# A change to a kernel

A Trainium2 kernel in Tile for eight cores. Each change is traced through the code before it is run; then its result is given, and at the end why.

## The inputs

From the reference program:

~~~python
D_MODEL = 2048
BATCH = 1
SEQ = 256
DEPTH = 1
CHUNK = 64
LEFT_CHUNKS = 8
BAND = (LEFT_CHUNKS + 1) * CHUNK
MEM_LEN = 256
A_HEADS = 16
A_HEAD_DIM = 64
A_WIDTH = A_HEADS * A_HEAD_DIM
MAX_REL = 128
B_HEADS = 16
QK_NOPE = 128
QK_ROPE = 64
V_HEAD = 128
Q_LORA = 512
KV_LORA = 512
ROPE_THETA = 10000.0
B_WIDTH = B_HEADS * V_HEAD
Q_BLOCK = 128
X_HEADS = 4
X_HEAD_DIM = D_MODEL // X_HEADS
D_FF = 5504
N_BRANCH = 2
IN_SPLITS = (A_WIDTH, 2 * A_WIDTH, 3 * A_WIDTH, 3 * A_WIDTH + Q_LORA,
             3 * A_WIDTH + Q_LORA + KV_LORA + QK_ROPE)
IN_COLS = 3 * A_WIDTH + Q_LORA + KV_LORA + QK_ROPE + N_BRANCH * D_MODEL
ALPHA = (2.0 * DEPTH) ** 0.25
BETA = (8.0 * DEPTH) ** -0.25
LN_EPS = 1e-5
RMS_EPS = 1e-6
NEG_INF = -1e30
kernel_name = 'hybrid_chunked_mla_macaron_deepnorm'
~~~

The reference program's inputs, by name, type and shape, before any split over the cores:

~~~text
x: bfloat16 [1, 256, 2048]
mem: bfloat16 [1, 256, 2048]
ffn1_w_in: bfloat16 [1, 2048, 11008]
ffn1_w_out: bfloat16 [1, 5504, 2048]
ln_ffn1_g: bfloat16 [1, 2048]
ln_ffn1_b: bfloat16 [1, 2048]
w_in: bfloat16 [1, 2048, 8256]
gate_bias: bfloat16 [1, 4096]
rel_bias: bfloat16 [1, 16, 257]
q_a_norm: bfloat16 [1, 512]
w_q_b: bfloat16 [1, 512, 3072]
kv_a_norm: bfloat16 [1, 512]
w_kv_b: bfloat16 [1, 512, 4096]
w_o_a: bfloat16 [1, 1024, 2048]
w_o_b: bfloat16 [1, 2048, 2048]
w_out: bfloat16 [1, 2048, 2048]
ln_mix_g: bfloat16 [1, 2048]
ln_mix_b: bfloat16 [1, 2048]
mem_ln_g: bfloat16 [1, 2048]
mem_ln_b: bfloat16 [1, 2048]
w_xq: bfloat16 [1, 2048, 2048]
w_xkv: bfloat16 [1, 2048, 4096]
w_xo: bfloat16 [1, 2048, 2048]
ln_x_g: bfloat16 [1, 2048]
ln_x_b: bfloat16 [1, 2048]
ffn2_w_in: bfloat16 [1, 2048, 11008]
ffn2_w_out: bfloat16 [1, 5504, 2048]
ln_ffn2_g: bfloat16 [1, 2048]
ln_ffn2_b: bfloat16 [1, 2048]
~~~

## The kernel

This version passes the check below. Parts that the changes do not touch are left out, as marked.

~~~python
import numpy as np
import concourse.bass as bass
from concourse import mybir
BF = mybir.dt.bfloat16
F32 = mybir.dt.float32
F16 = mybir.dt.float16
I32 = mybir.dt.int32
ACT = mybir.ActivationFunctionType
ALU = mybir.AluOpType
AX = mybir.AxisListType
GROUPS = [list(range(8))]
ALL = ("core_a", "core_b", "hbm")
PAIRS = ("core_a", "core_b")
ALPHA = float(2.0 ** 0.25)
NEG = -1e30
D = 2048
def input_shard_spec():
    return {
        "ffn1_w_out": (None, ALL, None),
        "ffn2_w_out": (None, ALL, None),
        "rel_bias": (None, ALL, None),
        "w_q_b": (None, None, ALL),
# ... lines 23 to 30 left out
def _tables():
    inv = 1.0 / (10000.0 ** (np.arange(0, 64, 2, dtype=np.float32) / 64))
    ang = np.arange(256, dtype=np.float32)[:, None] * inv[None, :]
    cos, sin = np.cos(ang), np.sin(ang)
    rope = np.concatenate([cos, cos, -sin, sin], axis=1).astype(np.float32)
    p = np.arange(128)
    ident = np.eye(128, dtype=np.float32)
    flip = ident[::-1].copy()
    blk = (p[:, None] % 16 == p[None, :] % 16).astype(np.float32) / D
    return rope, np.concatenate([ident, flip, blk], axis=1)
def kernel(tc, ins, outs):
# ... lines 42 to 48 left out
    window = []
    done = {}
    now = [0.0]
    dclk = [1.0]
    def arrive(key):
        done[key] = dclk[0] + 2.0
    def ld(dst, src):
        inst = sp.dma_start(out=dst, in_=src)
        size = float(np.prod(dst.shape)) * (2 if dst.shape[-1] >= 256 or dst.shape[-1] == 48 else 3.66)
        limit, total = (3.2e6 if len(window) < 24 else 1.15e6), size
        for earlier, amount in reversed(window):
            total += amount
            if total > limit:
                tc.add_manual_dep(
                    inst.ins,
                    earlier.ins.name,
                    mybir.DependencyInfo(mybir.DependencyClass.Sync, mybir.DependencyReason.DATA),
                    reason="load window",
                )
                break
        window.append((inst, size))
        dclk[0] = max(dclk[0], now[0]) + size / 330e3
        return inst
    with (
# ... lines 73 to 76 left out
        tc.sbuf_pool(name="tmp1", bufs=1) as t1p,
        tc.psum_pool(name="acc", bufs=6) as pacc,
        tc.psum_pool(name="tps", bufs=2) as ptp,
        tc.tile_pool(name="dr", bufs=1, space=bass.MemoryType.DRAM) as drp,
    ):
        rs_rx = [rx.tile([128, 8, 258], F16, name=f"rs_rx{h}") for h in range(2)]
        h_all = [rx.tile([128, 8, 16, 16], F16, name=f"h_all{h}") for h in range(2)]
        lat_all = rs_rx
        o_all = [rx.tile([128, 8, 384], F16, name=f"o_all{h}") for h in range(2)]
        m_all = rx.tile([128, 8, 512], F16, name="m_all")
        f_rx = [m_all[:].rearrange("p a b -> p (a b)")[:, bass.ts(h, D)] for h in range(2)]
        h_lo = [o_all[h][:, :, 0:256] for h in range(2)]
        shared = [t[:] for t in (*rs_rx, *h_all, *o_all, m_all)]
        const_f = cp.tile([128, 384], F32, name="const_f")
        act.dma_start(out=const_f[:], in_=const_d[:, :])
        ident = cp.tile([128, 128], BF, name="ident")
        flip = cp.tile([128, 128], BF, name="flip")
        dve.tensor_copy(ident[:], const_f[:, 0:128])
        identh = cp.tile([128, 128], F16, name="identh")
# ... lines 96 to 99 left out
        xh = wp.tile([128, 2, D], BF, name="xh", tag="s8a")
        w1 = ins["ffn1_w_in"][0].rearrange("(k p) n -> p k n", p=128)
        w2 = ins["ffn2_w_in"][0].rearrange("(k p) n -> p k n", p=128)
        def ffn_in_tile(name, c, w, step=4):
            t = wp.tile([128, 4, 1392], BF, name=f"{name}{c}", tag=f"fi{c}")
            for kk in range(0, 4, step):
                ts = slice(kk, kk + step)
                ks = slice(4 * c + kk, 4 * c + kk + step)
                ld(t[:, ts, 0:704], w[:, ks, bass.ds(pid * 688, 704)])
                ld(t[:, ts, 704:752], w[:, ks, bass.ds(pid * 688 + 6144, 48)])
                ld(t[:, ts, 752:1392], w[:, ks, bass.ds(pid * 688 + 5504, 640)])
            return t
        def small(dst, src):
            dclk[0] += 0.25
            sp.dma_start(out=dst, in_=src)
        own_x = cp.tile([128, 2, 256], BF, name="own_x")
        own_m = cp.tile([128, 2, 256], BF, name="own_m")
        ln_gb = {}
        def load_gb(nm):
            t = cp.tile([128, 2, 256], BF, name=f"gb_{nm}")
            for i, c in enumerate(("g", "b")):
                v = ins[f"{nm}_{c}"][0]
                small(t[:, i, :], bass.AP(v.tensor, v.offset, [[256, 8], [0, 16], [1, 256]]))
            ln_gb[nm] = t
        gain_d = drp.tile([1024], BF, name="gain_d")
        lgb = cp.tile([128, 1], BF, name="lgb")
        lg = cp.tile([128, 1], F32, name="lg")
        gbias = cp.tile([128, 4], BF, name="gbias")
        gbh = cp.tile([128, 4], F32, name="gbh")
        ext = drp.tile([2, 384], BF, name="ext")
        rel = ins["rel_bias"][0]
        rel_s = cp.tile([2, 384], BF, name="rel_s")
        rel_f = cp.tile([2, 1], F32, name="rel_f")
        hank = cp.tile([128, 2, 2, 128], BF, name="hank")
        rope_t = cp.tile([128, 2, 128], F32, name="rope_t")
        def small0():
            for g in range(2):
                small(own_m[:, g, :], ins["mem"][0][bass.ts(g, 16), :].rearrange("t (c f) -> c t f", c=8))
            load_gb("mem_ln")
            arrive("small")
        def small1():
            small(rel_s[:, 0:257], rel[:, :])
            small(gain_d[0:512], ins["q_a_norm"][0])
            small(gain_d[512:1024], ins["kv_a_norm"][0])
            for i in range(2):
                small(
                    gbias[:, 2 * i : 2 * i + 2],
                    ins["gate_bias"][0][bass.ds(pid * 256 + 2048 * i, 256)].rearrange("(m p) -> p m", p=128),
                )
        def small2():
            for h in range(2):
                small(
                    own_x[:, h, :],
                    x[bass.ds(pid * 16 + 128 * h, 16), :].rearrange("t (c f) -> c t f", c=8),
                )
            small(lgb[:], gain_d[bass.ds(pid * 128, 128)].rearrange("(p o) -> p o", o=1))
            load_gb("ln_ffn1")
            dve.tensor_copy(lg[:], lgb[:])
            dve.tensor_scalar(gbh[:], gbias[:], 0.5, None, ALU.mult)
            dve.tensor_copy(rel_f[:], rel_s[:, 256:257])
            dve.tensor_scalar(rel_s[:, 257:384], rel_s[:, 129:256], 0.0, rel_f[:, 0:1], ALU.mult, ALU.add)
        def small3():
            small(ext[:], rel_s[:])
            load_gb("ln_mix")
        def small4():
            small(rope_t[:], rope_d[:, :].rearrange("(h p) f -> p h f", p=128))
            load_gb("ln_x")
            for hd in range(2):
                for far in range(2):
                    e = ext[hd : hd + 1, 0:128]
                    small(hank[:, hd, far, :], bass.AP(e.tensor, e.offset + 1 + 128 * far, [[1, 128], [1, 128]]))
            load_gb("ln_ffn2")
        w1i = []
        for c in range(4):
            for h in range(2):
                ld(xh[:, h, bass.ts(c, 512)], x[bass.ts(h, 128), bass.ts(c, 512)])
            w1i.append(ffn_in_tile("f1i", c, w1, 4 if c in (1, 2) else 2))
            arrive(f"w1i{c}")
            (small0, small1, small2, small3)[c]()
        def up_slice(m):
            return slice(752 + 128 * m, 880 + 128 * m)
        fo_rem = cp.tile([128, D], BF, name="fo_rem")
        pool_e.memset(fo_rem[:], 0.0)
        def ffn_out_tiles(name):
            w = ins[name][0]
            tiles = []
            ld(fo_rem[0:48, :], w[640:688, :])
            for k in range(5):
                t = wp.tile([128, D], BF, name=f"{name}{k}", tag=f"fo{k}")
                ld(t[:], w[bass.ts(k, 128), :])
                tiles.append(t)
            return tiles + [fo_rem]
# ... lines 192 to 194 left out
        maskh = cp.tile([128, 128], BF, name="maskh")
        pool_e.memset(maskh[:], 0.0)
        pool_e.memset(maskh[0:64, 0:64], NEG)
        ones = cp.tile([128, 1], F32, name="ones")
        pool_e.memset(ones[:], 1.0)
        kaz, qaT, vaz, kpz, zg = [], [], [], [], []
        for h in range(2):
            t = cp.tile([128, 2, 128], F16, name=f"kaz{h}")
            pool_e.memset(t[:], 0.0)
            kaz.append(t)
            t = cp.tile([128, 2, 128], F16, name=f"vaz{h}")
            pool_e.memset(t[:], 0.0)
            vaz.append(t)
            qaT.append(cp.tile([128, 128], F16, name=f"qaT{h}"))
            kpz.append(cp.tile([128, 2, 128], F16, name=f"kpz{h}"))
            zg.append(cp.tile([128, 4, 128], F16, name=f"zg{h}"))
        def newton_rsqrt16(v, n, tag):
            y = tp.tile([128, n], F32, name="nw_y", tag=f"nw_y{tag}")
            dve.tensor_scalar(y[:].bitcast(I32), v.bitcast(I32), -0.5, 1597463007.0, ALU.mult, ALU.add)
            for off in (-3.0, -12.0):
                a = tp.tile([128, n], F32, name="nw_a", tag=f"nw_a{tag}")
                if n == 1:
                    dve.scalar_tensor_tensor(a[:], y[:], v, y[:], ALU.mult, ALU.mult)
                else:
                    dve.tensor_tensor(a[:], y[:], y[:], ALU.mult)
                    dve.tensor_tensor(a[:], a[:], v, ALU.mult)
                y2 = tp.tile([128, n], F32, name="nw_y", tag=f"nw_y{tag}")
# ... lines 222 to 224 left out
        def scale_gain(nm):
            g = ln_gb[nm][:, 0, :]
            act.activation(g, g, ACT.Copy, scale=0.0625)
        def ln_core(tag, t, st, gb, dst, lo=None):
            junk = t1p.tile([128, 256], BF, name="ln_junk")
            act.activation(junk[:], t, ACT.Square, accum_out=st[:, 1:2])
            yield 0, 2.4, 0
            ps = ptp.tile([128, 2], F32, name="ln_ps", tag="tp")
            pe.matmul(ps[:], blk, st[:], start=True, stop=True)
            mv = t1p.tile([128, 2], F32, name="ln_mv", tag=f"ln_mv{tag}")
            dve.tensor_copy(mv[:], ps[:])
            nv = t1p.tile([128, 1], F32, name="ln_nv", tag=f"ln_nv{tag}")
            dve.scalar_tensor_tensor(nv[:], mv[:, 0:1], mv[:, 0:1], mv[:, 1:2], ALU.mult, ALU.subtract)
            v = t1p.tile([128, 1], F32, name="ln_v", tag=f"ln_v{tag}")
            dve.tensor_scalar(v[:], nv[:], -1.0, 1e-5, ALU.mult, ALU.add)
            u = t1p.tile([128, 256], F32, name="ln_u", tag=f"ln_u{tag}")
# ... lines 241 to 244 left out
            if lo is None:
                dve.scalar_tensor_tensor(dst, u[:], y[:], gb[:, 1, :], ALU.mult, ALU.add)
            else:
                dve.scalar_tensor_tensor(u[:], u[:], y[:], gb[:, 1, :], ALU.mult, ALU.add)
                dve.tensor_copy(dst, u[:])
                dve.tensor_tensor(lo, u[:], dst, ALU.subtract)
            yield 0, 0.6 if lo is None else 1.2, 0
            return u
        def transpose_rows(dst, src):
            ps = ptp.tile([128, 2, 128], F16, name="tr_ps", tag="tp")
            for s in range(2):
                pe.transpose(ps[:, s, :], src[:, bass.ts(s, 128)], identh[:])
            for s in range(2):
                dve.tensor_copy(
                    dst.rearrange("f t (c s) -> f s c t", s=2)[:, s],
                    ps[:, s, :].rearrange("f (c t) -> f c t", t=16),
                )
# ... lines 262 to 265 left out
        ):
            sems = list(cc.sems)
            def gather(dst, src, pat="R p f -> S p R f", **sizes):
                sem = sems.pop()
                inc = cc.remote_dma_broadcast_einops(dst, src, remote_sem=sem, repeat=pat, **(dict(sizes=sizes) if sizes else {}))
                cc.wait_inc(sem, inc, acquire=[dst])
                return sent(np.prod(src.shape) / 32768)
            def scatter(dst, src):
                sem = sems.pop()
                inc = cc.remote_dma_broadcast_einops(
                    dst, src, remote_sem=sem,
                    rearrange="R (S p) (c f) -> S (c p) R f", sizes=dict(p=16, c=8),
                )
                cc.wait_inc(sem, inc, acquire=[dst])
                return sent(1.0)
            def sent(size):
                wait = min(max(dclk[0] - now[0], 0.0), 2.0)
                dclk[0] = max(dclk[0], now[0]) + 1.46 * size
                return 0.9 + 0.5 * wait + 1.46 * size
            tasks = []
            def spawn(gen, rank=1):
                tasks.append([rank, now[0], gen, None])
            def run():
                while tasks:
                    live = []
                    for i, (rank, ready, _, need) in enumerate(tasks):
                        if need is not None:
                            if need not in done:
                                continue
                            ready = max(ready, done[need])
                        live.append((max(ready, now[0]), rank, i))
                    assert live, [t[3] for t in tasks]
                    when, _, i = min(live)
                    now[0] = when
                    task = tasks[i]
                    try:
# ... lines 302 to 305 left out
                    if isinstance(got, str):
                        task[3] = got
                    else:
                        now[0] += got[0]
                        task[0], task[1], task[3] = got[2], now[0] + got[1], None
            def hlo(hf, k):
                return h_lo[hf].rearrange("p r (t k) -> p r t k", k=16)[:, :, :, k]
            def hk(hf, k):
                return h_all[hf][:].rearrange("p r t k -> p (r t) k")[:, :, k]
            KO = (5, 0, 1, 2, 3, 4)
            KF = (*range(8, 16), *range(8))
            resid = [cp.tile([128, 256], F32, name=f"resid{h}") for h in range(2)]
            def swiglu(dst, g_ps, u_ps, rows, n):
                th = tp.tile([128, n], F16, name="sw_th", tag="sw_th")
                act.activation(th[0:rows, :], g_ps, ACT.Tanh, scale=0.5)
                s = tp.tile([128, n], F32, name="sw_s", tag="sw_s")
                dve.scalar_tensor_tensor(s[0:rows, :], th[0:rows, :], 1.0, g_ps, ALU.add, ALU.mult)
                dve.tensor_tensor(dst, s[0:rows, :], u_ps, ALU.mult)
            aT = cp.tile([128, 6, 256], F16, name="aT")
            pool_e.memset(aT[:, 5, :], 0.0)
            def row_out(hf, lhs, wts, rank):
                part = tp.tile([128, D], F16, name="part")
                n = len(lhs)
                for c in range(4):
                    ps = pacc.tile([128, 512], F32, name="ro_ps", tag="acc")
                    for k in range(n):
                        pe.matmul(ps[:], lhs[k], wts[k][:, bass.ts(c, 512)], start=(k == 0), stop=(k == n - 1))
                    act.copy(part[:, bass.ts(c, 512)], ps[:])
                    yield n * 0.263, 0, rank
                yield 0, scatter(rs_rx[hf][:, :, 0:256], part[:]), 0
            def row_out_early(hf, lhs, wts):
                part = tp.tile([128, D], F16, name="part")
                pss = [pacc.tile([128, 512], F32, name="ro_ps", tag="acc") for _ in range(4)]
                n = len(lhs)
                for k in range(n):
                    for c in range(4):
                        pe.matmul(pss[c][:], lhs[k], wts[k][:, bass.ts(c, 512)], start=(k == 0), stop=(k == n - 1))
                    yield 1.05, 0, 0.9
                for c in range(4):
                    if c % 2:
                        dve.tensor_copy(part[:, bass.ts(c, 512)], pss[c][:])
                    else:
                        act.copy(part[:, bass.ts(c, 512)], pss[c][:])
                yield 0, scatter(rs_rx[hf][:, :, 0:256], part[:]) + 0.6, 0
            def ln_stage(hf, scale, gb, last=False, split=False):
                rs = rs_rx[hf][:, :, 0:256]
                s1 = t1p.tile([128, 4, 256], F16, name="s1")
                dve.tensor_tensor(s1[:], rs[:, 0:4, :], rs[:, 4:8, :], ALU.add)
                s2 = t1p.tile([128, 2, 256], F16, name="s2")
                dve.tensor_tensor(s2[:], s1[:, 0:2, :], s1[:, 2:4, :], ALU.add)
                s3 = t1p.tile([128, 256], F16, name="s3")
                dve.tensor_tensor(s3[:], s2[:, 0, :], s2[:, 1, :], ALU.add)
                t = t1p.tile([128, 256], F32, name="ln_t", tag=f"ln_t{hf}")
                st = tp.tile([128, 2], F32, name="ln_st")
                dve.scalar_tensor_tensor(t[:], s3[:], scale, resid[hf][:], ALU.mult, ALU.add, accum_out=st[:, 0:1])
                hb = t1p.tile([128, 256], BF if last else F16, name="ln_hb", tag=f"ln_hb{hf}")
                lo = tp.tile([128, 256], F16, name="ln_lo") if split else None
                xn = yield from ln_core(hf, t[:], st, gb, hb[:], lo[:] if split else None)
                if last:
                    gather(f_rx[hf], hb[:].bitcast(F16), "R (c p) f -> S (R p) (c f)", c=8)
                    return
                hT = tp.tile([128, 16, 16], F16, name="ln_hT")
                transpose_rows(hT[:], hb[:])
                lat = gather(h_all[hf][:].rearrange("p r t k -> p r (t k)"), hT[:].rearrange("p t k -> p (t k)"))
                r = resid[hf]
                if split:
                    lT = tp.tile([128, 16, 16], F16, name="ln_lT")
                    transpose_rows(lT[:], lo[:])
                    gather(h_lo[hf], lT[:].rearrange("p t k -> p (t k)"))
                    act.activation(r[:], xn[:], ACT.Copy, scale=ALPHA)
                else:
                    act.activation(r[:], hb[:], ACT.Copy, scale=ALPHA)
                done.setdefault(f"ln1_{hf}", now[0])
                yield 0.2, lat + 0.2, 0.9 + 0.1 * hf
            mT = cp.tile([128, 2, 16, 16], F16, name="mT")
            kxT = cp.tile([128, 4, 256], F16, name="kxT")
            vx = cp.tile([128, 2, 256], F16, name="vx")
            m_v = m_all[:].rearrange("p r (t k) -> p (r t) k", k=16)
            def mem_norm():
                yield "small"
                scale_gain("mem_ln")
                for g in range(2):
                    t = t1p.tile([128, 256], F32, name="ln_t", tag="ln_t0")
                    st = tp.tile([128, 2], F32, name="ln_st")
                    act.activation(t[:], own_m[:, g, :], ACT.Copy, accum_out=st[:, 0:1])
                    hb = t1p.tile([128, 256], F16, name="ln_hb", tag="ln_hb0")
                    yield from ln_core(0, t[:], st, ln_gb["mem_ln"], hb[:])
                    transpose_rows(mT[:, g], hb[:])
                for h in range(2):
                    act.activation(resid[h][:], own_x[:, h, :], ACT.Copy, scale=ALPHA)
                yield "oa0"
                lat = gather(m_all[:], mT[:].rearrange("p g t k -> p (g t k)"))
                yield 0, lat, 3.5
                done["mem"] = now[0]
            def mem_kv():
                yield "mem"
                yield "wv"
                for g in range(2):
                    ps = pacc.tile([128, 256], F32, name="vx_ps", tag="acc")
                    for k in range(16):
                        pe.matmul(ps[:], m_v[:, bass.ts(g, 128), k], W["wv"][:, k, :], start=(k == 0), stop=(k == 15))
                        if k % 4 == 3:
                            yield 0.53, 0, 1.25
                    act.copy(vx[:, g, :], ps[:])
                done["vx"] = now[0]
                yield "wk"
                for m in range(4):
                    ps = pacc.tile([128, 256], F32, name="kx_ps", tag="acc")
                    for k in range(16):
                        pe.matmul(ps[:], W["wk"][k // 8][:, k % 8, bass.ts(m, 128)], m_v[:, :, k], start=(k == 0), stop=(k == 15))
                        if k % 4 == 3:
                            yield 0.53, 0, 1.25
                    act.copy(kxT[:, m, :], ps[:])
                done["kx"] = now[0]
            xT = wp.tile([128, 16, 256], BF, name="xT", tag="s8b")
            wi = ins["w_in"][0].rearrange("(k p) n -> p k n", p=128)
            W = {}
            def ffn1():
                accs = [pacc.tile([128, 2, 256], F32, name=f"f1_{m}", tag="acc") for m in range(6)]
                def turn(c):
                    ps = ptp.tile([128, 4, 256], BF, name="xt_ps", tag="tp")
                    for kk in range(4):
                        for h in range(2):
                            pe.transpose(ps[:, kk, bass.ts(h, 128)], xh[:, h, bass.ts(4 * c + kk, 128)], ident[:])
                    act.copy(xT[:, 4 * c : 4 * c + 2, :], ps[:, 0:2])
                    dve.tensor_copy(xT[:, 4 * c + 2 : 4 * c + 4, :], ps[:, 2:4])
                turn(0)
                for c in range(4):
                    w = w1i[c]
                    yield f"w1i{c}"
                    def mm(kk, m):
                        k = 4 * c + kk
                        st, sp_ = (k == 0), (k == 15)
                        if m < 5:
                            pe.matmul(accs[m][:, 0, :], w[:, kk, bass.ts(m, 128)], xT[:, k, :], start=st, stop=sp_, skip_group_check=True)
                            pe.matmul(accs[m][:, 1, :], w[:, kk, up_slice(m)], xT[:, k, :], start=False, stop=sp_, skip_group_check=True)
                        else:
                            pe.matmul(accs[m][0:112, 0, :], w[:, kk, 640:752], xT[:, k, :], start=st, stop=sp_)
                    if c < 3:
# ... lines 445 to 450 left out
                        if c == 2:
                            load_vlk()
                            small4()
                            load_qk()
                    else:
                        for kk in range(2):
                            for m in range(6):
                                mm(kk, m)
                            yield 1.45, 0, 1
                        for m in (5, 0, 1, 2, 3, 4):
                            for kk in range(2, 4):
                                mm(kk, m)
                            if m < 5:
                                swiglu(aT[:, m, :], accs[m][:, 0, :], accs[m][:, 1, :], 128, 256)
                            else:
                                swiglu(aT[0:48, 5, :], accs[5][0:48, 0, :], accs[5][64:112, 0, :], 48, 256)
                            yield 0.53, 0, 1
                done["f1in"] = now[0]
                spawn(half(0), 1)
                spawn(half(1), 2)
            def load_wv():
                W["wv"] = wv = wp.tile([128, 16, 256], BF, name="wv", tag="s8a")
                for q in range(2):
                    ld(wv[:, bass.ts(q, 8), :], xkv[:, bass.ts(q, 8), bass.ds(pid * 256 + 2048, 256)])
                arrive("wv")
            def load_vlk():
                W["vlk"] = w_vlk = wp.tile([128, 16, 320], BF, name="w_vlk", tag="fi0")
                for q in range(2):
                    ks = bass.ts(q, 8)
                    ld(w_vlk[:, ks, 0:128], wi[:, ks, bass.ds(pid * 128 + 3072, 128)])
                arrive("lat")
                for q in range(2):
                    ks = bass.ts(q, 8)
                    ld(w_vlk[:, ks, 128:192], wi[:, ks, 4096:4160])
                    ld(w_vlk[:, ks, 192:320], wi[:, ks, bass.ds(pid * 128 + 2048, 128)])
                arrive("vlk")
            def load_qk():
                W["qk"] = w_qk = wp.tile([128, 16, 256], BF, name="w_qk", tag="fi1")
                for i in range(2):
                    for q in range(2):
                        ks = bass.ts(q, 8)
                        ld(w_qk[:, ks, bass.ts(i, 128)], wi[:, ks, bass.ds(pid * 128 + 1024 * i, 128)])
                arrive("qk")
            def load_gate(i):
                t = wp.tile([128, 16, 256], BF, name=f"wg{i}", tag=f"fi{2 + i}")
                for q in range(2):
                    ks = bass.ts(q, 8)
                    ld(t[:, ks, :], wi[:, ks, bass.ds(pid * 256 + 4160 + 2048 * i, 256)])
                W.setdefault("wg", []).append(t)
                arrive(f"wg{i}")
            def load_rest():
                yield "row1_1"
                W["wkvb"] = wkvb = wp.tile([128, 4, 512], BF, name="wkvb", tag="fo1")
                ld(wkvb[:], ins["w_kv_b"][0].rearrange("(k p) n -> p k n", p=128))
                W["wqb"] = wqb = wp.tile([128, 4, 384], BF, name="wqb", tag="fo2")
                ld(wqb[:], ins["w_q_b"][0].rearrange("(k p) n -> p k n", p=128))
                arrive("wb")
                load_gate(0)
                load_gate(1)
                W["woa"] = woa = wp.tile([128, 8, 256], BF, name="woa", tag="fo0")
                ld(woa[:], ins["w_o_a"][0].rearrange("(k p) n -> p k n", p=128))
                W["wob"] = []
                for q in range(2):
                    t = wp.tile([128, 8, 256], BF, name=f"wob{q}", tag=f"fo{3 + q}")
                    W["wob"].append(t)
                    ld(t[:], ins["w_o_b"][0].rearrange("(k p) n -> p k n", p=128)[:, bass.ts(q, 8), :])
                load_wv()
                W["wout"] = wout = wp.tile([128, 2, D], BF, name="wout", tag="s8b")
                for q in range(2):
                    ld(wout[:, q, :], ins["w_out"][0].rearrange("(k p) n -> p k n", p=128)[:, q, :])
                arrive("wo")
                W["wk"] = []
                for h, key in enumerate(("vlk1", "qk1")):
                    yield key
                    t = wp.tile([128, 8, 512], BF, name=f"wk{h}", tag=f"fi{h}")
                    for q in range(2):
                        ks = slice(8 * h + 4 * q, 8 * h + 4 * q + 4)
                        ld(t[:, bass.ts(q, 4), :], xkv[:, ks, bass.ds((pid // 2) * 512, 512)])
                    W["wk"].append(t)
                arrive("wk")
                W["wxq"] = wxq = wp.tile([128, 16, 512], BF, name="wxq", tag="s16")
                for q in range(4):
                    ld(wxq[:, bass.ts(q, 4), :], ins["w_xq"][0].rearrange("(k p) n -> p k n", p=128)[:, bass.ts(q, 4), :])
                arrive("wxq")
                W["w2i"] = [None] * 4
                for c, key in ((2, "g1"), (3, "g1"), (0, "kx"), (1, "kx")):
                    if c == 0:
                        yield "vx"
                        W["wxo"] = wxo = wp.tile([128, 2, D], BF, name="wxo", tag="s8a")
                        for q in range(2):
                            ld(wxo[:, q, :], ins["w_xo"][0].rearrange("(k p) n -> p k n", p=128)[:, q, :])
                        arrive("wxo")
                    yield key
                    W["w2i"][c] = ffn_in_tile("f2i", c, w2, 2)
                    arrive(f"w2i{c}")
                yield "y1"
                W["w2o"] = ffn_out_tiles("ffn2_w_out")
                arrive("w2o")
            def rope(dst, src, hf, heads):
                tab = rope_t[:, hf, :]
                t1 = t1p.tile([128, heads, 64], F32, name="rp1")
                t2 = t1p.tile([128, heads, 64], F32, name="rp2")
                for i in range(heads):
                    s = src[:, bass.ts(i, 64)]
                    dve.tensor_tensor(t1[:, i, :], s, tab[:, 0:64], ALU.mult)
                    dve.tensor_tensor(t2[:, i, 0:32], s[:, 32:64], tab[:, 64:96], ALU.mult)
                    dve.tensor_tensor(t2[:, i, 32:64], s[:, 0:32], tab[:, 96:128], ALU.mult)
                dve.tensor_tensor(dst, t1[:].rearrange("p a b -> p (a b)"), t2[:].rearrange("p a b -> p (a b)"), ALU.add)
            def mixer_proj(hf):
                yield "lat"
                w_vlk = W["vlk"]
                lps = pacc.tile([128, 128], F32, name="lat_ps", tag="acc")
# ... lines 563 to 568 left out
                lat = tp.tile([128, 258], F16, name="lat")
                sq = t1p.tile([128, 128], F32, name="sq")
                act.activation(sq[:], lps[:], ACT.Square)
                dve.tensor_scalar(lat[:, 0:128], lps[:], lg[:], None, ALU.mult)
                dve.scalar_tensor_tensor(lat[:, 128:256], lps[:], lg[:], lat[:, 0:128], ALU.mult, ALU.subtract)
                spawn(proj_rest(hf), 1 + 0.1 * hf)
                yield 0, 0.6, 0
                sps = ptp.tile([128, 1], F32, name="ss_ps", tag="tp")
                pe.matmul(sps[:], sq[:], ones[:], start=True, stop=True)
                dve.tensor_copy(lat[:, 256:257].bitcast(BF), sps[:])
                dve.tensor_tensor(lat[:, 257:258].bitcast(BF), sps[:], lat[:, 256:257].bitcast(BF), ALU.subtract)
                yield 0.3, gather(lat_all[hf][:], lat[:]), 0
            def proj_rest(hf):
                yield "qk"
                yield "vlk"
                w_vlk, w_qk = W["vlk"], W["qk"]
                ps = pacc.tile([128, 2, 128], F32, name="qk_ps", tag="acc")
                for i in range(2):
                    for k in range(16):
                        pe.matmul(ps[:, i], w_qk[:, k, bass.ts(i, 128)], hk(hf, k), start=(k == 0), stop=(k == 15))
                    yield 1.06, 0, 1 + 0.1 * hf
                done[f"qk{hf}"] = now[0]
                act.activation(qaT[hf][:], ps[:, 0, :], ACT.Copy, scale=0.125)
                act.copy(kaz[hf][0:64, 0, :], ps[0:64, 1, :])
                act.copy(kaz[hf][64:128, 1, :], ps[64:128, 1, :])
                ps = pacc.tile([128, 192], F32, name="vlk_ps", tag="acc")
                for k in range(16):
                    pe.matmul(ps[:], hk(hf, k), w_vlk[:, k, 128:320], start=(k == 0), stop=(k == 15))
                    if k == 7:
                        yield 0.8, 0, 1 + 0.1 * hf
                yield 0.8, 0, 1 + 0.1 * hf
                done[f"vlk{hf}"] = now[0]
                for i in range(2):
                    act.copy(vaz[hf][:, i, bass.ts(i, 64)], ps[:, 64 + 64 * i : 128 + 64 * i])
                kp = tp.tile([128, 3, 64], F16, name="kp")
                dve.memset(kp[:, 1, :], 0.0)
                rope(kp[:, 0, :], ps[:, 0:64], hf, 1)
                dve.tensor_copy(kp[:, 2, :], kp[:, 0, :])
                spawn(gates(hf), 1.4 + 0.2 * hf)
                spawn(att_a(hf), 0)
                yield 0, 1.2, 0
                kps = ptp.tile([128, 2, 128], F16, name="kp_ps", tag="tp")
                kpf = kp[:].rearrange("p a b -> p (a b)")
                pe.transpose(kps[:, 0, :], kpf[:, 0:128], identh[:])
                pe.transpose(kps[:, 1, :], kpf[:, 64:192], identh[:])
                act.copy(kpz[hf][:], kps[:])
                done[f"kp{hf}"] = now[0]
            def gates(hf):
                yield "wg0"
                yield "wg1"
                ps = pacc.tile([128, 4, 128], F32, name="g_ps", tag="acc")
                for i in range(4):
                    for k in range(16):
                        pe.matmul(ps[:, i], W["wg"][i // 2][:, k, bass.ts(i % 2, 128)], hk(hf, k), start=(k == 0), stop=(k == 15))
                        if k == 7:
                            yield 0.53, 0, 1.4 + 0.2 * hf
                    yield 0.53, 0, 1.4 + 0.2 * hf
                for i in range(4):
                    act.activation(zg[hf][:, i, :], ps[:, i, :], ACT.Tanh, scale=0.5, bias=gbh[:, i : i + 1])
                done[f"g{hf}"] = now[0]
            oT = [tp.tile([128, 3, 128], F16, name="oT") for _ in range(2)]
            knT, vB = [None, None], [None, None]
            def softmax(s_ps, n, scale, tag):
                mx = t1p.tile([128, 1], F32, name="sm_mx", tag=f"sm_mx{tag}")
                dve.tensor_reduce(mx[:], s_ps, AX.X, ALU.max, negate=True)
                if scale is not None:
                    m2 = t1p.tile([128, 1], F32, name="sm_m2", tag=f"sm_m2{tag}")
                    dve.tensor_tensor(m2[:], mx[:], scale, ALU.mult)
                    mx = m2
                p = t1p.tile([128, n], F16, name="sm_p", tag=f"smp{tag}")
                sm = t1p.tile([128, 1], F32, name="sm_s", tag=f"sm_s{tag}")
                act.activation(p[:], s_ps, ACT.Exp, bias=mx[:], scale=1.0 if scale is None else scale, accum_out=sm[:])
                yield 0, 1.5, 0
                rs = t1p.tile([128, 1], F32, name="sm_r", tag=f"sm_r{tag}")
                dve.reciprocal(rs[:], sm[:])
                act.activation(p[:], p[:], ACT.Copy, scale=rs[:])
                yield 0, 0.8, 0
                return p
            def transpose_p(p, nb, tag):
                pT = t1p.tile([128, nb, 128], F16, name="pT", tag=f"pT{tag}")
                ps = ptp.tile([128, nb, 128], F16, name="pT_ps", tag="tp")
                for b in range(nb):
                    pe.transpose(ps[:, b, :], p[:, bass.ts(b, 128)], identh[:])
                dve.tensor_copy(pT[:], ps[:])
                yield 0.07 * nb, 0.5, 0
                return pT
            def a_head(hf, i, res):
                nb = hf + 1
                ps = pacc.tile([128, 128 * nb], F32, name="sa_ps", tag="acc")
# ... lines 658 to 663 left out
                yield 0.13 * nb, 0.2, 0
                p = yield from softmax(ps[:], 128 * nb, None, f"a{i}")
                res[i] = yield from transpose_p(p, nb, f"a{i}")
                done[f"ah{hf}{i}"] = now[0]
            def att_a(hf):
                nb = hf + 1
                pTs = [None, None]
                if hf:
                    yield "oa0"
                yield 0, 0.6, 0
                for i in range(2):
                    spawn(a_head(hf, i, pTs), 0)
                yield f"ah{hf}0"
                yield f"ah{hf}1"
                ps = pacc.tile([128, 128], F32, name="oa_ps", tag="acc")
                for i in range(2):
                    for b in range(nb):
                        pe.matmul(ps[:], vaz[b][:, i, :], pTs[i][:, b, :], start=(i == 0 and b == 0), stop=(i == 1 and b == nb - 1))
                act.copy(oT[hf][:, 0, :], ps[:])
                yield 0.13 * nb, 0.4, 0
                done[f"oa{hf}"] = now[0]
            def mla_proj(hf):
                yield "wb"
                wqb, wkvb = W["wqb"], W["wkvb"]
                la = lat_all[hf]
                v = t1p.tile([128, 2], F32, name="rms_v", tag=f"rms_v{hf}")
# ... lines 690 to 694 left out
                qs = t1p.tile([128, 1], F32, name="rms_qs", tag=f"rms_qs{hf}")
                dve.tensor_scalar(qs[:], y[:, 0:1], float(192 ** -0.5), None, ALU.mult)
                ps = pacc.tile([128, 512], F32, name="kv_ps", tag="acc")
# ... lines 698 to 704 left out
                kn = tp.tile([128, 2, 2, 128], F16, name="kn", tag="kq")
                dve.tensor_scalar(kn[:, 0], psv[:, :, 0, :], y[:, 1:2], None, ALU.mult)
                dve.scalar_tensor_tensor(kn[:, 1], psv[:, :, 0, :], y[:, 1:2], kn[:, 0], ALU.mult, ALU.subtract)
                vb = cp.tile([128, 2, 128], F16, name=f"vb{hf}")
                act.activation(vb[:], psv[:, :, 1, :], ACT.Copy, scale=y[:, 1:2])
                vB[hf] = vb
                qps = pacc.tile([128, 2, 128], F32, name="qn_ps", tag="acc")
# ... lines 712 to 718 left out
                pps = pacc.tile([128, 2, 64], F32, name="qp_ps", tag="acc")
# ... lines 720 to 726 left out
                qn = tp.tile([128, 2, 2, 128], F16, name="qn", tag="kq")
                act.copy(qn[:, 0], qps[:])
                kps = ptp.tile([128, 2, 2, 128], F16, name="kn_ps", tag="tp")
                for u in range(2):
                    for i in range(2):
                        pe.transpose(kps[:, u, i, :], kn[:, u, i, :], identh[:])
                kt = cp.tile([128, 2, 2, 128], F16, name=f"knT{hf}")
                act.copy(kt[:], kps[:])
                knT[hf] = kt
                qp = tp.tile([128, 128], F16, name="qp")
# ... lines 737 to 739 left out
                qps2 = ptp.tile([128, 128], F16, name="qpT_ps", tag="tp")
                pe.transpose(qps2[:], qp[:], identh[:])
                qpT = tp.tile([128, 128], F16, name="qpT")
                act.copy(qpT[:], qps2[:])
                yield 0.1, 0.4, 0
                done[f"kn{hf}"] = now[0]
                return qs, qn, qpT
            def b_head(hf, i, qs, qn, qpT):
                nb = hf + 1
                ps = pacc.tile([128, 128 * nb], F32, name="sb_ps", tag="acc")
# ... lines 750 to 756 left out
                yield 0.3 * nb, 0.2, 0
                p = yield from softmax(ps[:], 128 * nb, qs[:], f"b{i}")
                pT = yield from transpose_p(p, nb, f"b{i}")
                ops = pacc.tile([128, 128], F32, name="ob_ps", tag="acc")
                for b in range(nb):
                    pe.matmul(ops[:], vB[b][:, i, :], pT[:, b, :], start=(b == 0), stop=(b == nb - 1))
                act.copy(oT[hf][:, 1 + i, :], ops[:])
                yield 0.07 * nb, 0.4, 0
                done[f"bh{hf}{i}"] = now[0]
            def mixer_out(hf):
                yield "wo"
                woa, wob, wout = W["woa"], W["wob"], W["wout"]
                zT = tp.tile([128, 2, 128], F16, name="zT")
                za = t1p.tile([128, 2, 128], F32, name="za")
                for m in range(2):
                    ps = pacc.tile([128, 2, 128], F32, name="y_ps", tag="acc")
                    ms = bass.ts(m, 128)
                    for r in range(8):
                        pe.matmul(ps[:, 0, :], woa[:, r, ms], o_all[hf][:, r, 0:128], start=(r == 0), stop=(r == 7))
                    yield 0.53, 0, 1.2 + 0.1 * hf
                    for k in range(16):
                        j = 1 + k % 2
                        pe.matmul(ps[:, 1, :], wob[k // 8][:, k % 8, ms], o_all[hf][:, k // 2, bass.ts(j, 128)], start=(k == 0), stop=(k == 15))
                    yield 1.06, 0, 1.2 + 0.1 * hf
                    if m == 0:
                        yield f"g{hf}"
                    for i in range(2):
                        dve.scalar_tensor_tensor(za[:, i, :], zg[hf][:, 2 * i + m, :], 1.0, ps[:, i, :], ALU.add, ALU.mult)
                    dve.tensor_tensor(zT[:, m, :], za[:, 0, :], za[:, 1, :], ALU.add)
                done[f"y{hf}"] = now[0]
                yield 0, 0.7, 0
                yield from row_out(hf, [zT[:, k, :] for k in range(2)], [wout[:, k, :] for k in range(2)], 1.2 + 0.1 * hf)
            xscale = float(512 ** -0.5)
            def cross(hf):
                wxq = W["wxq"]
                ps = pacc.tile([128, 4, 128], F32, name="xq_ps", tag="acc")
                for m in range(4):
                    for k in range(16):
                        pe.matmul(ps[:, m], wxq[:, k, bass.ts(m, 128)], hk(hf, k), start=(k == 0), stop=(k == 15))
                    yield 1.06, 0, 1.22 + 0.1 * hf
                qx = tp.tile([128, 4, 128], F16, name="qx", tag="kq")
                act.activation(qx[:, 0:2], ps[:, 0:2], ACT.Copy, scale=xscale)
                dve.tensor_scalar(qx[:, 2:4], ps[:, 2:4], xscale, None, ALU.mult)
                yield 0, 0.5, 0
                yield "kx"
                ps = pacc.tile([128, 256], F32, name="sx_ps", tag="acc")
                for m in range(4):
                    pe.matmul(ps[:], qx[:, m, :], kxT[:, m, :], start=(m == 0), stop=(m == 3))
                yield 0.53, 0.1, 0
                p = yield from softmax(ps[:], 256, None, f"x{hf}")
                pT = yield from transpose_p(p, 2, f"x{hf}")
                ops = pacc.tile([128, 2, 128], F32, name="ox_ps", tag="acc")
                for m in range(2):
                    for b in range(2):
                        pe.matmul(ops[:, m, :], vx[:, b, bass.ts(m, 128)], pT[:, b, :], start=(b == 0), stop=(b == 1))
                ox = tp.tile([128, 2, 128], F16, name="ox")
                act.copy(ox[:, 0], ops[:, 0])
                dve.tensor_copy(ox[:, 1], ops[:, 1])
                yield 0.27, 0.4, 0
                yield "wxo"
                wxo = W["wxo"]
                yield from row_out(hf, [ox[:, k, :] for k in range(2)], [wxo[:, k, :] for k in range(2)], 1.22 + 0.1 * hf)
            def ffn2(hf):
                hs = bass.ts(hf, 128)
                yield "w2i1"
                w2i = W["w2i"]
                for m in (5, 0, 1, 2, 3, 4):
                    ps = pacc.tile([128, 2, 128], F32, name="f2_ps", tag="acc")
                    for k in KF:
                        w, kk = w2i[k // 4], k % 4
                        st, sp_ = (k == KF[0]), (k == KF[-1])
                        if m < 5:
                            pe.matmul(ps[:, 0], w[:, kk, bass.ts(m, 128)], hk(hf, k), start=st, stop=sp_)
                        else:
                            pe.matmul(ps[0:112, 0], w[:, kk, 640:752], hk(hf, k), start=st, stop=sp_)
                    yield 1.06, 0, 3 + 0.1 * hf
                    if m < 5:
# ... lines 834 to 836 left out
                        swiglu(aT[:, m, hs], ps[:, 0, :], ps[:, 1, :], 128, 128)
                    else:
                        swiglu(aT[0:48, 5, hs], ps[0:48, 0, :], ps[64:112, 0, :], 48, 128)
                yield 0, 0.9, 3 + 0.1 * hf
                yield "w2o"
                yield from row_out(hf, [aT[:, k, hs] for k in KO], [W["w2o"][k] for k in KO], 3 + 0.1 * hf)
            def half(hf):
                hs = bass.ts(hf, 128)
                if hf == 0:
                    scale_gain("ln_ffn1")
                    yield from row_out_early(hf, [aT[:, k, hs] for k in KO], [w1o[k] for k in KO])
                else:
                    yield from row_out(hf, [aT[:, k, hs] for k in KO], [w1o[k] for k in KO], 1.1)
                done[f"row1_{hf}"] = now[0]
                yield from ln_stage(hf, 0.25, ln_gb["ln_ffn1"], split=True)
                yield from mixer_proj(hf)
                qs, qn, qpT = yield from mla_proj(hf)
                yield f"kp{hf}"
                if hf:
                    yield "bh00"
                    yield "bh01"
                for i in range(2):
                    spawn(b_head(hf, i, qs, qn, qpT), 0)
                yield f"oa{hf}"
                yield f"bh{hf}0"
                yield f"bh{hf}1"
                yield 0, gather(o_all[hf][:], oT[hf][:].rearrange("p a b -> p (a b)")), 1.2 + 0.1 * hf
                if hf == 0:
                    for nm in ("ln_mix", "ln_x", "ln_ffn2"):
                        scale_gain(nm)
                yield from mixer_out(hf)
                yield from ln_stage(hf, 0.5, ln_gb["ln_mix"])
                yield "wxq"
                yield from cross(hf)
                yield from ln_stage(hf, 1.0, ln_gb["ln_x"])
                yield from ffn2(hf)
                yield from ln_stage(hf, 0.25, ln_gb["ln_ffn2"], last=True)
                for q in range(2):
                    eng = act if q and hf else sp
                    eng.dma_start(out=out[0, hs, bass.ts(q, 1024)].bitcast(F16), in_=f_rx[hf][:, bass.ts(q, 1024)])
            spawn(ffn1(), 1)
            spawn(mem_norm(), 0)
            spawn(mem_kv(), 5)
            spawn(load_rest(), 0)
            run()
~~~

## The check

Each version is built for the chip and then run in the instruction-level simulator with its race detector on. The run must end, and the outputs must be finite and agree with the reference within bounds. A version can fail by a data race, a semaphore race, a deadlock, NaN or inf, wrong values, a read of memory that it has not written, or a refusal by the build. The simulator fills memory that was never written with NaN and refuses most reads of bytes that still belong to an earlier tile. Tile gives a tile its slot at its first write; tiles of one tag take their slots in the order in which the code first writes them, while other ready work may be reordered; a deadlock over slots is found when the kernel is built. The race detector takes semaphore waits and drains, with what follows from them, as order. Queue order serves between TensorE's matmuls and transposes, except in the row-tile case below; on another engine it does not order a compute instruction's write after an earlier compute instruction's read, whatever the distance. It also counts as data races, when nothing orders them, two engines on one PSUM bank and 32-partition quadrant, reads included; two matmuls from different row tiles of one tiling mode into one bank and quadrant; and two Pool instructions in which different Q7 cores both read or both write the same 16 partitions, the cores being counted from each operand's start partition. A wait on an engine's compute instruction covers its earlier compute instructions. Most reads of SBUF or PSUM bytes last written under another tensor's name are refused, padding included.

## Change 1, to the kernel above

~~~diff
--- before.py
+++ after.py
@@ -331,8 +331,9 @@
                     for k in range(n):
                         pe.matmul(ps[:], lhs[k], wts[k][:, bass.ts(c, 512)], start=(k == 0), stop=(k == n - 1))
                     act.copy(part[:, bass.ts(c, 512)], ps[:])
-                    yield n * 0.263, 0, rank
-                yield 0, scatter(rs_rx[hf][:, :, 0:256], part[:]), 0
+                    if n > 2:
+                        yield n * 0.263, 0, rank
+                yield (0 if n > 2 else 4 * n * 0.263), scatter(rs_rx[hf][:, :, 0:256], part[:]), 0
             def row_out_early(hf, lhs, wts):
                 part = tp.tile([128, D], F16, name="part")
                 pss = [pacc.tile([128, 512], F32, name="ro_ps", tag="acc") for _ in range(4)]
@@ -399,6 +400,15 @@
                 done["mem"] = now[0]
             def mem_kv():
                 yield "mem"
+                yield "wk"
+                for m in range(4):
+                    ps = pacc.tile([128, 256], F32, name="kx_ps", tag="acc")
+                    for k in range(16):
+                        pe.matmul(ps[:], W["wk"][k // 8][:, k % 8, bass.ts(m, 128)], m_v[:, :, k], start=(k == 0), stop=(k == 15))
+                        if k % 4 == 3:
+                            yield 0.53, 0, 1.25
+                    act.copy(kxT[:, m, :], ps[:])
+                done["kx"] = now[0]
                 yield "wv"
                 for g in range(2):
                     ps = pacc.tile([128, 256], F32, name="vx_ps", tag="acc")
@@ -408,15 +418,6 @@
                             yield 0.53, 0, 1.25
                     act.copy(vx[:, g, :], ps[:])
                 done["vx"] = now[0]
-                yield "wk"
-                for m in range(4):
-                    ps = pacc.tile([128, 256], F32, name="kx_ps", tag="acc")
-                    for k in range(16):
-                        pe.matmul(ps[:], W["wk"][k // 8][:, k % 8, bass.ts(m, 128)], m_v[:, :, k], start=(k == 0), stop=(k == 15))
-                        if k % 4 == 3:
-                            yield 0.53, 0, 1.25
-                    act.copy(kxT[:, m, :], ps[:])
-                done["kx"] = now[0]
             xT = wp.tile([128, 16, 256], BF, name="xT", tag="s8b")
             wi = ins["w_in"][0].rearrange("(k p) n -> p k n", p=128)
             W = {}
@@ -514,7 +515,6 @@
                     t = wp.tile([128, 8, 256], BF, name=f"wob{q}", tag=f"fo{3 + q}")
                     W["wob"].append(t)
                     ld(t[:], ins["w_o_b"][0].rearrange("(k p) n -> p k n", p=128)[:, bass.ts(q, 8), :])
-                load_wv()
                 W["wout"] = wout = wp.tile([128, 2, D], BF, name="wout", tag="s8b")
                 for q in range(2):
                     ld(wout[:, q, :], ins["w_out"][0].rearrange("(k p) n -> p k n", p=128)[:, q, :])
@@ -528,19 +528,19 @@
                         ld(t[:, bass.ts(q, 4), :], xkv[:, ks, bass.ds((pid // 2) * 512, 512)])
                     W["wk"].append(t)
                 arrive("wk")
+                load_wv()
                 W["wxq"] = wxq = wp.tile([128, 16, 512], BF, name="wxq", tag="s16")
                 for q in range(4):
                     ld(wxq[:, bass.ts(q, 4), :], ins["w_xq"][0].rearrange("(k p) n -> p k n", p=128)[:, bass.ts(q, 4), :])
                 arrive("wxq")
                 W["w2i"] = [None] * 4
-                for c, key in ((2, "g1"), (3, "g1"), (0, "kx"), (1, "kx")):
-                    if c == 0:
-                        yield "vx"
+                for c, key in ((2, "g1"), (3, "g1"), (0, "kx"), (1, "vx")):
+                    yield key
+                    if c == 1:
                         W["wxo"] = wxo = wp.tile([128, 2, D], BF, name="wxo", tag="s8a")
                         for q in range(2):
                             ld(wxo[:, q, :], ins["w_xo"][0].rearrange("(k p) n -> p k n", p=128)[:, q, :])
                         arrive("wxo")
-                    yield key
                     W["w2i"][c] = ffn_in_tile("f2i", c, w2, 2)
                     arrive(f"w2i{c}")
                 yield "y1"
@@ -604,7 +604,7 @@
                 dve.memset(kp[:, 1, :], 0.0)
                 rope(kp[:, 0, :], ps[:, 0:64], hf, 1)
                 dve.tensor_copy(kp[:, 2, :], kp[:, 0, :])
-                spawn(gates(hf), 1.4 + 0.2 * hf)
+                spawn(gates(hf), 1.19 + 0.015 * hf)
                 spawn(att_a(hf), 0)
                 yield 0, 1.2, 0
                 kps = ptp.tile([128, 2, 128], F16, name="kp_ps", tag="tp")
@@ -621,8 +621,8 @@
                     for k in range(16):
                         pe.matmul(ps[:, i], W["wg"][i // 2][:, k, bass.ts(i % 2, 128)], hk(hf, k), start=(k == 0), stop=(k == 15))
                         if k == 7:
-                            yield 0.53, 0, 1.4 + 0.2 * hf
-                    yield 0.53, 0, 1.4 + 0.2 * hf
+                            yield 0.53, 0, 1.19 + 0.015 * hf
+                    yield 0.53, 0, 1.19 + 0.015 * hf
                 for i in range(4):
                     act.activation(zg[hf][:, i, :], ps[:, i, :], ACT.Tanh, scale=0.5, bias=gbh[:, i : i + 1])
                 done[f"g{hf}"] = now[0]
@@ -773,11 +773,11 @@
                     ms = bass.ts(m, 128)
                     for r in range(8):
                         pe.matmul(ps[:, 0, :], woa[:, r, ms], o_all[hf][:, r, 0:128], start=(r == 0), stop=(r == 7))
-                    yield 0.53, 0, 1.2 + 0.1 * hf
+                    yield 0.53, 0, 1.2 + 0.01 * hf
                     for k in range(16):
                         j = 1 + k % 2
                         pe.matmul(ps[:, 1, :], wob[k // 8][:, k % 8, ms], o_all[hf][:, k // 2, bass.ts(j, 128)], start=(k == 0), stop=(k == 15))
-                    yield 1.06, 0, 1.2 + 0.1 * hf
+                    yield 1.06, 0, 1.2 + 0.01 * hf
                     if m == 0:
                         yield f"g{hf}"
                     for i in range(2):
@@ -785,7 +785,7 @@
                     dve.tensor_tensor(zT[:, m, :], za[:, 0, :], za[:, 1, :], ALU.add)
                 done[f"y{hf}"] = now[0]
                 yield 0, 0.7, 0
-                yield from row_out(hf, [zT[:, k, :] for k in range(2)], [wout[:, k, :] for k in range(2)], 1.2 + 0.1 * hf)
+                yield from row_out(hf, [zT[:, k, :] for k in range(2)], [wout[:, k, :] for k in range(2)], 1.2 + 0.01 * hf)
             xscale = float(512 ** -0.5)
             def cross(hf):
                 wxq = W["wxq"]
@@ -860,7 +860,7 @@
                 yield f"oa{hf}"
                 yield f"bh{hf}0"
                 yield f"bh{hf}1"
-                yield 0, gather(o_all[hf][:], oT[hf][:].rearrange("p a b -> p (a b)")), 1.2 + 0.1 * hf
+                yield 0, gather(o_all[hf][:], oT[hf][:].rearrange("p a b -> p (a b)")), 1.2 + 0.01 * hf
                 if hf == 0:
                     for nm in ("ln_mix", "ln_x", "ln_ffn2"):
                         scale_gain(nm)
~~~

### Trace

1. Hunks in order.
 - `row_out`: with n=2 the per-column yield goes, and its cost moves to the last yield. Touches `part`, tag `acc`, `rs_rx`.
 - `mem_kv`: the kxT block moves ahead of the vx block. Touches `W["wk"]`, `W["wv"]`, `m_v`, `kxT`, `vx`, keys `kx`, `vx`.
 - `load_rest`: `load_wv()` moves from before `wout` to after `arrive("wk")` (tag `s8a`).
 - `load_rest`, w2i loop: keys become g1, g1, kx, vx; wxo (tag `s8a`) loads at c=1 instead of c=0.
 - `gates`: ranks become 1.19 + 0.015·hf.
 - `mixer_out` and the o gather in `half`: ranks become 1.2 + 0.01·hf.

2. `row_out`, n=2. For c=0..3 two matmuls write `ps` [128,512] F32, which is 2048 bytes, one bank; `act.copy` then reads it. All four tiles are emitted without a yield, each filled and copied before the next is made. With six `acc` slots, does any matmul wait for a slot whose reader needs a later matmul? Each copy depends only on its own pair. The charged cost is 4·2·0.263 = 2.104, equal to four times 0.526. With n=6 the condition holds and nothing differs. The start and stop flags are untouched, so the sums stay the same.

3. Slots of `s8a`: xh, then wv, then wxo. Is this still the first-write order? wv is loaded after both wk tiles; wxo is loaded after `yield key` with key `vx`. `done["vx"]` is set only after the last wv matmul is emitted, so every wv reader precedes the wxo load in the code. xh's readers are ffn1's transposes, and ffn1 ends before `row1_1`. The order holds.

4. Slots `fi0` and `fi1`: f1i0 and f1i1, then w_vlk and w_qk, then wk0 and wk1, then f2i0 and f2i1. f2i0 follows `yield "kx"`, set after 4·16 matmuls over both wk tiles. f2i1 follows `vx`, and `load_rest` has passed `kx` by then. Slots `fi2` and `fi3` still wait on `g1`; are gates(0)'s reads of wg emitted by then? Both gates share ready keys and gates(0) has the lower rank, and Tile in any case tracks a read that comes later as a reader of its own tile. The old keys were also g1, so this edge is not new.

5. Can the generators wait in a circle? `load_rest` needs row1_1, vlk1, qk1, g1, kx, vx, y1. vlk1 and qk1 come from `proj_rest(1)`. kx needs `mem` and `wk`, loaded before the g1 wait. vx needs `wv`, also before it. g1 needs wg0 and wg1, earlier still. cross needs wxq, then kx, then wxo; wxo needs g1, kx and vx. y1 needs wo and g1. No key depends on itself.
 The SP queue has the same shape: wk's loads wait on matmuls whose weights were loaded earlier; wv's wait on xh's readers; wxo's wait on vx matmuls whose wv load is ahead of it. This closes the load deadlock.

6. `acc` slots held open across yields with matmuls still to come. After `ffn1` (six tiles) and `row_out_early` (four), per half there is one main tile (proj, mixer_out, cross or ffn2) and one gates or proj_rest tile, plus one in `mem_kv`: 2+2+1 = 5, under six. Score tiles are fully written before their softmax yields, and ACT or DVE frees them. Raising gates from 1.4/1.6 to 1.19/1.205 finishes them earlier, so the overlap with mixer_out shrinks. The omitted parts of a_head and b_head are not printed; the visible part gives no seventh open tile.

7. Buffers rewritten across cores. `h_all[hf]` is rewritten by the gather in the mix `ln_stage`. gates(hf) reads it through `hk(hf, k)`. `mixer_out` yields `g{hf}` before its first `scalar_tensor_tensor`, so gates is fully emitted first.
 `m_all` is rewritten as `f_rx` in the last `ln_stage`. Readers are kx and vx matmuls; cross waits on `wxo`, loaded only after `vx`, so both precede. Between remote writers, the printed `acquire=[dst]` wait is unchanged.

8. Who writes `vx` before cross reads it? Formerly `vx` was done before `kx`, so `yield "kx"` in `cross` covered `pe.matmul(ops[:, m, :], vx[:, b, ...], ...)`. Now `kx` is done first and `yield "wxo"` comes after that read. No key closes it; only the emission clock does.
 If `kx` became ready exactly while cross(0) waited, cross would use 0.53+0.1, softmax 1.5+0.8, transpose 0.14+0.5, about 3.6, of which about 2.9 leaves the PE to others. `mem_kv` needs 2·4·0.53 = 4.24. vx would then be read before it was written. So the pass needs `mem_kv` to be well ahead.

9. Estimate of that lead. wk is 2·128·8·512 elements, about 4.2e6/2 bytes in total, 6.4 µs; wv follows by 3.2 µs; wxq by another 6.4 µs. Cross cannot start before `wxq`, so wv has arrived at least 6 µs earlier.
 Before cross(0)'s softmax, half 0 goes through the o gather (about 3), mixer_out (3.2+2.1), scatter (about 3), the LayerNorm stage (over 3) and a gather (about 3), then 4·1.06 of projection. `mem_kv` at 1.25 yields to mixer_out of both halves (1.2, 1.21) and cross(0) (1.22), yet can fill the communication gaps. It needs 8.5 for kx and 4.24 for vx.
 Half 1's mixer_out takes about 5.3 of the gaps after half 0's; roughly 5 remain there, about 3 during the o gather, and more in the attention softmax waits. The total of 12.7 is near what fits. The schedule is deterministic, but lines of `run`, `ln_core` and `mla_proj` are left out, so the exact order cannot be formed.

10. Data values. `kxT` and `vx` blocks are moved verbatim; each PSUM tile still starts at k=0 and stops at k=15. The Trainium skill's PSUM page says a first matmul's flag clears the bits of the whole bank in its quadrants, and each `mem_kv` tile is one group in its own bank, so interleaving with other generators leaves its sum alone.

11. Weighing. Slots, keys, `h_all` and `m_all` all close. The riskiest access is cross's read of `vx`, held by no key, only by the modelled clock: wv arrives before wxq, and the scatter, LayerNorm and gather delays give `mem_kv` its time. A miss would be a read of `vx` before any write. The estimate leans to `mem_kv` finishing first, with real doubt; the forecast is a pass, with a read of unwritten memory as the alternative.

Verdict before the run: it passes the check (chance of passing: 66 in 100).

### Result

The version read memory that it had not written, or went out of bounds.

~~~text
concourse.bass_interp.WorkerFailure: Worker process crashed during simulation: 2 (exit code 1), 3 (exit code 1), 4 (exit code 1), 5 (exit code 1), 6 (exit code 1), 7 (exit code 1), 8 (exit code 1)
Worker 2 raised RuntimeError: Attempt to read data for sbuf tensor vx_244 (id: 58) accessed memory that's uninitialized
(The other workers' errors are in this exception's `raised`, and on stderr.)
~~~

## Trying a fix

Step 8 found it: `vx_244` (id 58) in worker 2's message is the tile `vx`, read by the `ox_ps` matmuls of `cross`. The moved `kx` block lets `cross` past its only key. A repair must supply `yield "vx"` before that read.

~~~diff
--- before.py
+++ after.py
@@ -806,4 +806,5 @@
                 p = yield from softmax(ps[:], 256, None, f"x{hf}")
                 pT = yield from transpose_p(p, 2, f"x{hf}")
+                yield "vx"
                 ops = pacc.tile([128, 2, 128], F32, name="ox_ps", tag="acc")
                 for m in range(2):
~~~

`done["vx"]` is set only after both copies into `vx` are emitted, so both halves now read a written tile. `mem_kv` needs only `mem`, `wk` and `wv`, none of which depends on `cross`, so no circle forms. No `acc` tile is open in `cross` during the wait. The changed interleaving leaves some risk of a slot deadlock or of a second, hidden fault among the reordered generators; a pass is much likelier. Chance of passing: 87 in 100.

The patched version passed the check.

The pass confirms that `yield "vx"` cures the fault. The patched version was not run on a chip. The cause's "its only key" is too wide: `cross` also has `yield "wxo"`, but after the read. That a repair "must supply" `yield "vx"` is too strict as well: by the code, `yield "wxo"` moved ahead of the `ox_ps` matmuls would also order the read, since `wxo` is loaded only after `vx` is done (not run). The patch keeps every line of change 1; it gives up only the freedom to emit a half's `ox_ps` matmuls and what follows them in `cross` before `vx` is done. The scores and softmax still need no `vx`.

## Why change 1 failed

The generators emit instructions in the order in which `run` picks them, and a reader emitted before its writer gets no dependency on it. The rule comes from the code: a key orders only what was emitted before it was set. Before the change `done["vx"]` was set ahead of `done["kx"]`, so `yield "kx"` covered both tiles. By the code a chip would be harmed: wherever those matmuls read a part of `vx` not yet written, they would take whatever SBUF held (not run).

The trace in hindsight. Step 8 found the fault and wrote "No key closes it; only the emission clock does". Steps 9 and 11 then let an admitted guess decide: "The estimate leans to `mem_kv` finishing first".

The estimate never worked out when `mem` is set: `mem_norm` sets it only after `yield 0, lat, 3.5`. The third number becomes the task's rank, so that last step waits behind every ready task of lower rank. That line was printed and pointed towards lateness. Step 9 also put `mem_kv` at 1.25 from its start: `spawn(mem_kv(), 5)` gives it rank 5, and the yields of `"mem"` and `"wk"` set only `task[3]`, so its first four matmuls wait at rank 5. Its list of what goes ahead of rank 1.25 also left out `gates`, which this change moves to 1.19 and 1.205: eight yields of 0.53 in each half, about 8.5 in all.

Step 5 asked only whether keys form a circle, not whether each read has one. The patched version supplies the missing key and leaves the ranks as they were, so the outcome no longer rests on the estimate.

To carry over. When two blocks of a generator-scheduled kernel swap places, list every read that relied on the later block's `done` key and make sure that the code still emits the write first, for example by a key set after it, by the order of one generator or by a `spawn` of the reader after the write; a modelled clock or rank does not order a read emitted before its writer.
